# A change to a kernel

A Trainium2 kernel in raw Bass. Each change is traced through the code before it is run; then its result is given, and at the end why.

## The inputs

From the reference program:

~~~python
D_MODEL = 1024
BATCH = 1
SEQ = 256
DEPTH = 1
DEC_BATCH = 8
DEC_SEQ = 4
PAST_LEN = 1024
PAGE_SIZE = 128
NSA_HEADS = 8
NSA_KV_HEADS = 2
NSA_GROUP = NSA_HEADS // NSA_KV_HEADS
NSA_DH = 64
CMP_BLOCK = 32
CMP_STRIDE = 16
CMP_HIDDEN = 128
SLC_BLOCK = 64
SLC_TOPK = 16
WINDOW = 512
Q_BLOCK = 128
HG_HEADS = 4
HG_DK = 128
HG_DV = 128
HG_CHUNK = 64
N_EXPERTS = 32
TOP_K = 4
D_EXPERT = D_MODEL
SWIGLU_LIMIT = 7.0
SWIGLU_ALPHA = 1.702
EPS = 1e-6
NEG_INF = -1e30
FORCE_SCORE = 1e4
Q_W = NSA_HEADS * NSA_DH
KV_W = NSA_KV_HEADS * NSA_DH
NSA_GATE_W = 3 * NSA_HEADS
HG_QK_W = HG_HEADS * HG_DK
HG_V_W = HG_HEADS * HG_DV
SPLIT_SIZES = (Q_W, KV_W, KV_W, KV_W, KV_W, KV_W, KV_W, NSA_GATE_W, HG_QK_W, HG_QK_W, HG_V_W, HG_V_W, D_MODEL, D_MODEL)
IN_W = sum(SPLIT_SIZES)
kernel_name = 'nsa_hgrn2_gated_moe_decode_step'
~~~

The reference program's inputs, by name, type and shape:

~~~text
x_prompt: float32 [1, 256, 1024]
x_sample: float32 [8, 4, 1024]
c_prompt: float32 [1, 1024]
c_sample: float32 [8, 1024]
cache_cmp: float32 [1, 80, 128, 2, 2, 64]
cache_sel: float32 [1, 80, 128, 2, 2, 64]
state_win: float32 [1, 8, 512, 2, 2, 64]
state_hgrn: float32 [1, 8, 4, 128, 128]
page_table: int32 [8, 8]
w_ada: float32 [1, 1024, 6144]
b_ada: float32 [1, 6144]
norm_mix_pre: float32 [1, 1024]
norm_mix_post: float32 [1, 1024]
norm_ffn_pre: float32 [1, 1024]
norm_ffn_post: float32 [1, 1024]
w_in: float32 [1, 1024, 5400]
cmp_pe: float32 [1, 2, 32, 64]
cmp_w1: float32 [1, 2, 2048, 128]
cmp_w2: float32 [1, 2, 128, 64]
hg_lb_logits: float32 [2, 512]
hg_norm: float32 [1, 128]
w_branch_a: float32 [1, 512, 1024]
w_branch_b: float32 [1, 512, 1024]
w_out: float32 [1, 1024, 1024]
w_router: float32 [1, 1024, 32]
b_router: float32 [1, 32]
w_up: float32 [1, 32, 1024, 2048]
b_up: float32 [1, 32, 2048]
w_down: float32 [1, 32, 1024, 1024]
b_down: float32 [1, 32, 1024]
~~~

## The kernel

This version passes the check below. Parts that the changes do not touch are left out, as marked.

~~~python
from contextlib import ExitStack
import numpy as np
import concourse.bass as bass
from concourse import mybir
F32 = mybir.dt.float32
I32 = mybir.dt.int32
U32 = mybir.dt.uint32
ALU = mybir.AluOpType
ACT = mybir.ActivationFunctionType
AX = mybir.AxisListType.X
P = 128
D = 1024
KD = D // P
TP, NB, TS = 256, 8, 4
NS = NB * TS
PAST, PAGE = 1024, 128
NPG = PAST // PAGE
G, R, DH, H = 2, 4, 64, 8
WIN = 512
NCMP = PAST // 16 - 1
NCMP_P = TP // 16 - 1
HH, DK = 4, 128
E, TOPK = 32, 4
# ... lines 24 to 33 left out
ROWS = (P, P, NS)
SLOT = 64
# ... lines 36 to 86 left out
    at = np.arange(PAST)
    _put("ndsel", np.concatenate([-(qpos[:, None] - (8 * (at % P) + at // P)[None, :]), new], 1))
    at = np.arange(WIN)
    d = qpos[:, None] - (PAST - WIN + 4 * (at % P) + at // P)[None, :]
    _put("ndwin", np.concatenate([np.where(d < WIN, -d, FAR), new], 1))
    _put("ndcs", -(qpos[:, None] - (16 * np.arange(64)[None, :] + 31)))
    return np.concatenate(_cat, 1).astype(np.float32)
# ... lines 94 to 102 stand in the diff
    SLABS += [("a", _n), ("w", _n - 5)]
SLABS += [("a", 10), ("a", 11), ("w", NZ - 2), ("w", NZ - 1)]
FRONT = 6
# ... lines 106 to 113 left out
STEP_OF = {name: (sem, n + 1) for sem, names in STEPS.items() for n, name in enumerate(names)}
# ... lines 115 to 120 left out
        before = [s for s in after_ if s in todo]
# ... lines 122 to 164 left out
        for half in range(2):
# ... lines 166 to 173 left out
        for n, (s, (engine, us, before)) in enumerate(todo.items()):
# ... lines 175 to 180 left out
        engine, us, _ = todo.pop(s)
# ... lines 182 to 191 left out
ORDER = (2, 0, 1)
PIECES = 6 * E
def build(nc, A, O):
    with ExitStack() as ctx:
        arena_w = 53200
        arena = ctx.enter_context(nc.sbuf_tensor("arena", [P, arena_w], F32))
        banks = [ctx.enter_context(nc.psum_tensor(f"bank{i}", [P, 512], F32)) for i in range(8)]
        sems = {}
        def S(name):
            name = STEP_OF[name][0] if name in STEP_OF else name
            if name not in sems:
                sems[name] = ctx.enter_context(nc.semaphore(name))
            return sems[name]
        def after(eng, name):
            eng.wait_ge(S(name), STEP_OF[name][1])
# ... lines 207 to 212 left out
        def view(a, n, *shape):
            v = arena[:, a:a + n]
            if len(shape) == 2:
                v = v.rearrange("p (a b) -> p a b", b=shape[1])
            elif len(shape) == 3:
                v = v.rearrange("p (a b c) -> p a b c", b=shape[1], c=shape[2])
            elif len(shape) == 4:
                v = v.rearrange("p (a b c d) -> p a b c d", b=shape[1], c=shape[2], d=shape[3])
            return v
        ctab = take(CONST.shape[1])
        def C(name, rows=P, r0=0):
            o, w = CONSTS[name]
            return ctab[r0:r0 + rows, o:o + w]
        ident = C("ident")
# ... lines 227 to 230 left out
        gate_rows = take(2 * D, 2, D)
        mod_rows_at = place["at"]
        mod_rows = take(4 * D, 2, 2, D)
        ones = take(P)
        wr = take(KD * E, KD, E)
        br = take(E)
        tab = take(3 * E).bitcast(I32)
# ... lines 238 to 244 left out
        def tiny(n):
            a = sm["at"]
            sm["at"] = a + n
            assert sm["at"] <= 768
            return small[:, a:a + n]
        eps_t = tiny(1)
        ss = tiny(4)
        rt_ = tiny(4)
        rstd = tiny(4)
# ... lines 254 to 258 left out
        imp, impg, cand = tiny(32), tiny(32), tiny(32)
        lowest, dropj = tiny(2), tiny(2)
        dmask = tiny(32)
        pconst = tiny(2)
        hss, hrt, hrs = tiny(12), tiny(12), tiny(12)
        top8 = tiny(24).rearrange("p (a b) -> p a b", b=8)
        top8i = tiny(8)
        idxf = tiny(4)
        cntf = tiny(2)
        slot0 = tiny(3)
        sq2 = tiny(6).rearrange("p (a b) -> p a b", b=2)
        wst = tiny(1)
        wts = tiny(12).rearrange("p (a b) -> p a b", b=4)
        wsum, wrec, negtop = tiny(3), tiny(3), tiny(3)
# ... lines 273 to 278 stand in the diff
        gates = take(2 * KD * (TP + NS), NGATE, TP + NS)
        free0 = place["at"]
        kvT = view(n_t, 2 * 16 * 512, 2, 16, 512)
        c9 = view(n_t, D)
        sc32 = view(n_t + D, D)
        hT_at = n_t + 2 * 16 * 512
# ... lines 285 to 293 left out
        peT = view(misc + 10 * P + KD * 32 + 4 * P, 32)
        prow = view(misc + 10 * P + KD * 32 + 4 * P + 64, 2 * P, 2, P)
# ... lines 296 to 323 left out
        modd = internal("modd", (1 + NS, 4 * D))
# ... lines 325 to 329 left out
        def link(eng, key, ins):
            order[key] += 1
            ins.then_inc(S(f"own_{key}"), 1)
            eng.wait_ge(S(f"own_{key}"), order[key])
        fr = {"at": free0}
        def ftake(n, *shape):
            a = fr["at"]
            fr["at"] = a + n
            assert fr["at"] <= arena_w, fr["at"] - arena_w
            return view(a, n, *shape)
# ... lines 340 to 383 left out
        vm = ftake(NB * DK, NB, DK)
# ... lines 385 to 390 left out
        att_s = ftake(P, HH, NS)
        fr["at"] = work0
        wo_at = fr["at"]
# ... lines 394 to 399 stand in the diff
        lg = ftake(3 * E, 3, E)
        oneh = ftake(3 * 4 * E, 3, 4, E)
        mk = ftake(3 * E, 3, E)
        nchT = ftake(P)
        rank = ftake(3 * E, 3, E)
        slotb = ftake(E)
        roww = ftake(E)
# ... lines 407 to 414 stand in the diff
        xr_pairs = xr.rearrange("p (m t v) -> p m v t", m=2, v=2)
# ... lines 416 to 430 stand in the diff
        R_ = len(ring)
        xl = view(ring_at + 6 * 2 * D, 3 * D, 3, D)
        gate_last = view(ring_at + 8 * 2 * D, 2 * D, 2, D)
        bdown = view(ring_at + 9 * 2 * D, D)
        gath = view(ring_at + 10 * 2 * D, 9 * D, 9, D)
        onr = view(scr_at, 3 * 4 * E, 3, 4, E)
        val_at = CONSTS["chunk0"][0] + NCHUNK
        val = view(val_at, 3 * E, 3, E)
        assert val_at + 3 * E <= x_at - 2 * D
        wT = view(low, 3 * P)
        diag = view(low + 512, 4 * P, 4, P)
# ... lines 442 to 452 left out
        def _(sp):
            sp.dma_start(ctab[:, 0:FIRST], A["const"][:, 0:FIRST]).then_inc(S("ld_const0"), 16)
            sp.dma_start(pt8[0:NPG], A["page_table"].rearrange("b n -> n b"), allow_slow_non_contiguous=True).then_inc(S("ld_pt8"), 16)
            sp.dma_start(c9[0:1], A["c_prompt"]).then_inc(S("ld_c"), 16)
            sp.dma_start(c9[1:1 + NB], A["c_sample"]).then_inc(S("ld_c"), 16)
# ... lines 458 to 530 left out
            sp.dma_start(s0, A["state_hgrn"][0].rearrange("b h k v -> k (b h) v")).then_inc(S("ld_s0"), 16)
            sp.dma_start(O[8][0, 0].rearrange("h k v -> k h v"), state).then_inc(S("st_state"), 16)
# ... lines 533 to 537 left out
            def broadcast_rows(dst, col, name):
                sp.dma_start(dst[:, 0], modd[0:1, col:col + D].broadcast_to([P, D])).then_inc(S(name), 16)
                sp.dma_start(dst[0:NS, 1], modd[1:1 + NS, col:col + D]).then_inc(S(name), 16)
            def load_branch(k):
# ... lines 542 to 545 left out
                else:
                    sp.dma_start(wbr[k], A["w_branch_b"][0, P * (k - 4):P * (k - 4) + P]).then_inc(S("ld_wa"), 16)
# ... lines 548 to 553 left out
            for k in range(6, 8):
                load_branch(k)
            sp.wait_ge(S("s_state"), 8)
            sp.dma_start(O[9][0].rearrange("b h k v -> k (b h) v"), s0).then_inc(S("st_state"), 16)
# ... lines 558 to 563 stand in the diff
            w_up, w_down = A["w_up"][0], A["w_down"][0]
            def load_piece(n):
                e, q = n // 6, n % 6
                if q < 4:
                    src = w_up[e, 2 * P * q:2 * P * (q + 1)].rearrange("(p k) n -> p k n", k=2)
                    dst = ring[n % R_].rearrange("p (k n) -> p k n", k=2)
                else:
                    src = w_down[e, 4 * P * (q - 4):4 * P * (q - 3)].rearrange("(p k) n -> p k n", k=4)
                    dst = ring[n % R_].rearrange("p (k n) -> p k n", k=4)
                sp.dma_start(dst, src).then_inc(S(f"ld_piece{n % R_}"), 16)
            sp.wait_ge(S("mT"), KD)
# ... lines 575 to 592 stand in the diff
                e, q = (n - R_) // 6, (n - R_) % 6
                if q == 0:
                    until = sp.value_load(tab[0:1, 2 * E + e:2 * E + e + 1], min_val=0, max_val=CMAX - 1)
                sp.wait_ge(S("piece_used"), until * 12 + 2 * (q + 1))
# ... lines 597 to 601 left out
            sp.dma_start(bdown[0:E], A["b_down"][0]).then_inc(S("ld_bias"), 16)
# ... lines 603 to 616 left out
            sp.wait_ge(S("st_state"), 64)
        @block.tensor
        def _(pe):
# ... lines 620 to 629 left out
            nc.tensor.transpose(banks[4][:, 64:88], brow[0:24], ident[0:24, 0:24]).then_inc(S("peT_ps"), 1)
# ... lines 631 to 650 left out
            def position_terms():
                after(pe, "peT")
                pe.wait_ge(S("hT"), 3)
                for s in range(32):
                    for v in range(2):
                        half = slice(DH * v, DH * v + DH)
# ... lines 657 to 662 left out
            def convolve(g, first, past):
                for s in range(first, past):
                    for v in range(2):
                        half = slice(DH * v, DH * v + DH)
# ... lines 667 to 670 left out
            def modulation(i):
                n = SLABS[i][1]
                bank = banks[4 + n % 2] if n < FRONT else banks[7 * (n % 2)]
# ... lines 674 to 721 left out
            def compressed_scores():
# ... lines 723 to 735 left out
                for s in range(32):
                    for v in range(2):
                        half = slice(DH * v, DH * v + DH)
# ... lines 739 to 771 left out
            def window_keys(b):
# ... lines 773 to 776 left out
                bank = to_ring("win", b)
# ... lines 778 to 789 left out
            def selected_keys(b):
                pe.wait_ge(S(landed[b]), 32)
                for half in range(2):
                    bank = to_ring("sel", 2 * b + half)
# ... lines 794 to 899 left out
            for i in range(2):
                bank = to_ring("pq", 2 * i)
# ... lines 902 to 904 left out
                bank = to_ring("pq", 2 * i + 1)
# ... lines 906 to 937 left out
            def values_of(u):
# ... lines 939 to 943 left out
                for t in range(tiles):
                    for g in range(G):
                        if branch:
                            o = OFF[("vs", "vw")[branch - 1]] + DH * g
                            val = z[:, t, o:o + DH]
                        else:
                            val = vcb[0:NCMP_P, NB, DH * g:DH * g + DH]
# ... lines 951 to 1031 left out
            def new_states(first, past):
                for n in range(first, past):
                    h, half = n % HH, n // HH
# ... lines 1035 to 1075 left out
            for n in range(KD):
                if n >= 2:
                    pe.wait_ge(S("mT"), n - 1)
                a, b = banks[2 * (n % 2)], banks[2 * (n % 2) + 1]
                for k in range(4):
                    mm(a[:, 0:TP + NS], wbr[k][:, P * n:P * n + P], onT[:, k], start=k == 0, stop=k == 3)
# ... lines 1082 to 1087 stand in the diff
                for j in range(4):
# ... lines 1089 to 1136 stand in the diff
            pe.wait_ge(S("ld_bias"), 64)
            for e in range(E):
                before = pe.value_load(tab[0:1, E + e:E + e + 1], min_val=0, max_val=CMAX)
                upto = pe.value_load(tab[0:1, e:e + 1], min_val=1, max_val=CMAX)
                with pe.Fori(before, upto) as c:
                    pe.wait_ge(S("xcT"), c + 1)
# ... lines 1143 to 1146 left out
                    for q in range(8):
                        n = 6 * e + q // 2
                        if q % 2 == 0:
                            pe.wait_ge(S(f"ld_piece{n % R_}"), 16 * (n // R_) + 16)
# ... lines 1151 to 1212 left out
        def _(act):
            fn = nc.scalar.activation
# ... lines 1215 to 1285 left out
            def keys_out(what, b, half):
                bank = from_ring(what, b if what == "win" else 2 * b + half)
# ... lines 1288 to 1291 left out
            def probs_out(what, n, used):
                bank = from_ring(what, n)
# ... lines 1294 to 1323 left out
            for i in range(2):
                bank = from_ring("pq", 2 * i)
                fn(qT[:, :, P * i:P * i + P], bank[:].rearrange("p (r t) -> p r t", r=R), ACT.Copy, scale=0.125).then_inc(S("tr"), 1)
                bank = from_ring("pq", 2 * i + 1)
# ... lines 1328 to 1334 left out
            for n in range(2):
                bank = from_ring("out", n)
# ... lines 1337 to 1341 left out
            def exps_of(u):
# ... lines 1343 to 1345 left out
                for r in range(R):
                    at = R * (u % 2) + r
                    last = fn(sP[u % 2][:, r, 0:width], sP[u % 2][:, r, 0:width], ACT.Exp, bias=pr_max[:, at:at + 1],
                              accum_out=pr_sum[:, at:at + 1])
# ... lines 1350 to 1415 left out
            fn(sb_[:, 5], sb_[:, 0], ACT.Exp, scale=-1.0).then_inc(S("ebT"), 1)
# ... lines 1417 to 1420 left out
            fn(sb_[:, 6], sb_[:, 6], ACT.Exp).then_inc(S("kd_e"), 1)
# ... lines 1422 to 1427 left out
            act.wait_ge(S("o_ps"), 2 * HH + 1)
            for h in range(HH):
                last = nc.scalar.copy(oh_s[0:NS, h], banks[5][NS * h:NS * h + NS, 0:DK])
            last.then_inc(S("oh_cp"), 1)
            more_gates(2, len(LEFT))
            hgrn_rms(2, oh_s, osq_s)
            hgrn_out_a(2)
            def square_sums(n, i):
                r = ROWS[i]
                if i == 2:
                    act.wait_ge(S("out_ps"), 1)
                    for j in range(4):
                        last = nc.scalar.copy(orow[0:r, 256 * j:256 * j + 256], banks[5][32 * j:32 * j + 32, 0:256])
                    link(act, "act", last)
                    last = fn(scr[0:r], orow[0:r], ACT.Square, accum_out=sq2[0:r, i, 0:1])
                else:
                    for half in range(2):
                        act.wait_ge(S("out_ps"), 2 * n + half)
                        last = fn(scr[0:r, 512 * half:512 * half + 512], banks[(6, 2)[i] + half][:], ACT.Square,
                                  accum_out=sq2[0:r, i, half:half + 1])
                last.then_inc(S("sq2"), 1)
            def root(i, seq):
                r = ROWS[i]
                act.wait_ge(S("ss"), seq + 1)
                fn(rt_[0:r, i:i + 1], ss[0:r, i:i + 1], ACT.Sqrt, bias=eps_t[0:r], scale=1.0 / D).then_inc(S("rms"), 1)
            def squares_then_root(src, i, name, count):
                r = ROWS[i]
# ... lines 1455 to 1474 stand in the diff
            xcT_half = xcT.rearrange("p (s k) t -> p k s t", s=2)
            act.wait_ge(S("xcT_ps"), 1)
            nc.scalar.copy(xcT_half, by_half).then_inc(S("xcT"), 1)
            for i in ORDER:
                r = ROWS[i]
                last = fn(wts[0:r, i], top8[0:r, i, 0:4], ACT.Exp, bias=negtop[0:r, i:i + 1], accum_out=wsum[0:r, i:i + 1])
            last.then_inc(S("wexp"), 1)
            after(act, "tab")
            n_chunks = act.value_load(tab[0:1, E - 1:E], min_val=E, max_val=CMAX)
            with act.Fori(0, n_chunks) as c:
                act.wait_ge(S("gate"), c + 1)
                fn(sg, gt, ACT.Sigmoid, scale=1.702).then_inc(S("sig"), 1)
                act.wait_ge(S("xr_ps"), c + 2)
                nc.scalar.copy(xr, banks[5][:]).then_inc(S("xr"), 1)
                act.wait_ge(S("xcT_ps"), c + 2)
                nc.scalar.copy(xcT_half, by_half).then_inc(S("xcT"), 1)
                act.wait_ge(S("piece_used"), c * 12 + 12)
                act.wait_ge(S("st_yc"), c * 32)
                nc.scalar.copy(yc, banks[4][:]).then_inc(S("yc"), 1)
            after(act, "wT_ps")
            nc.scalar.copy(wT[0:E, 0:TP + NS], banks[5][0:E, 0:TP + NS]).then_inc(S("wT"), 1)
            act.wait_ge(S("st_yc"), n_chunks * 32)
            nc.scalar.copy(gathered, eps_t).then_inc(S("all_out"), 1)
            for n, i in enumerate(ORDER):
                r = ROWS[i]
                if i == 2:
                    after(act, "comb_ps")
                    for half in range(2):
# ... lines 1503 to 1509 stand in the diff
        def _(dve):
            V = nc.vector
            V.memset(sc32[0:32], 0.0).then_inc(S("zeroed"), 1)
            V.memset(ones, 1.0)
            V.memset(eps_t, EPS)
# ... lines 1515 to 1519 left out
            V.tensor_copy(pt_f[0:NPG], pt8[0:NPG]).then_inc(S("pt_f"), 1)
# ... lines 1521 to 1523 left out
            V.tensor_copy(idxu, idx_f).then_inc(S("idx"), 1)
            after(dve, "sct_ps")
            V.tensor_copy(scT, banks[7][:, 0:KD * 32].rearrange("p (k r) -> p k r", r=32)).then_inc(S("sct"), 1)
            after(dve, "peT_ps")
            V.tensor_copy(peT, banks[4][:, 0:32])
            V.tensor_copy(biasT, banks[4][:, 64:88]).then_inc(S("peT"), 1)
# ... lines 1530 to 1558 left out
                    V.tensor_copy(pconst, banks[7][:, 256:258]).then_inc(S("pconst"), 1)
# ... lines 1560 to 1581 left out
            V.tensor_copy(vcb[0:NCMP, 4:8], banks[5][0:NCMP, :].rearrange("p (b c) -> p b c", b=4)).then_inc(S("comp_v"), 1)
            link(dve, "dve", V.tensor_copy(ss[:, 3:4], eps_t))
            V.tensor_copy(ss[:, 3:4], eps_t).then_inc(S("affine"), 1)
# ... lines 1585 to 1595 left out
                V.tensor_copy(knT, banks[0][:, P:P + 2 * NS].rearrange("p (n t) -> p n t", n=2)).then_inc(S("sq"), 1)
# ... lines 1597 to 1626 left out
                V.tensor_tensor(imp3[:, :, 0:14], imp3[:, :, 0:14], sSc[:, :, 3:56:4], ALU.add).then_inc(S("imp"), 1)
# ... lines 1628 to 1652 left out
            V.tensor_copy(vcb[0:NCMP_P, 8], banks[5][0:NCMP_P, 160:160 + P]).then_inc(S("own_v"), 1)
# ... lines 1654 to 1657 left out
            V.tensor_tensor(mod[:, 6:8], mod[:, 6:8], wn[:, 4:6], ALU.mult).then_inc(S("mod_w"), 1)
# ... lines 1659 to 1703 left out
            V.tensor_tensor(lb, lb, oml, ALU.subtract).then_inc(S("lb_d"), 1)
# ... lines 1705 to 1752 left out
            V.tensor_scalar(hf2, hf2, -1.0, 1.0, ALU.mult, ALU.add).then_inc(S("hk"), 1)
# ... lines 1754 to 1796 left out
                V.tensor_tensor(att, banks[4][:, 0:P], C("tri"), ALU.mult).then_inc(S("att"), 1)
# ... lines 1798 to 1824 left out
            V.tensor_copy(ss[:, 3:4], eps_t).then_inc(S("s_free"), 1)
# ... lines 1826 to 1833 left out
            V.tensor_tensor(sb_[:, 6], sb_[:, 6], sb_[:, 2], ALU.mult).then_inc(S("s_kq"), 1)
# ... lines 1835 to 1849 left out
            for n in range(8):
                h, half = n % HH, n // HH
# ... lines 1852 to 1855 left out
            V.tensor_copy(ss[:, 3:4], eps_t).then_inc(S("onS"), 1)
            dve.wait_ge(S("gate_out"), NGATE)
            for n in range(KD):
# ... lines 1859 to 1862 left out
                V.tensor_tensor(mT[:, n], ga, gb, ALU.add).then_inc(S("mT"), 1)
            def root_taken(i, seq):
                r = ROWS[i]
                dve.wait_ge(S("rms"), seq + 1)
                link(dve, "dve", V.reciprocal(rstd[0:r, i:i + 1], rt_[0:r, i:i + 1]))
            def summed(i, n):
                r = ROWS[i]
                dve.wait_ge(S("sq2"), n)
                V.tensor_tensor(ss[0:r, i:i + 1], sq2[0:r, i, 0:1], sq2[0:r, i, 1:2], ALU.add).then_inc(S("ss"), 1)
            def residual(i, seq, halves, to, name, x=x, gate_rows=gate_rows):
                r = ROWS[i]
                root_taken(i, seq)
                for c, src in halves:
                    w = src.shape[-1]
                    last = V.scalar_tensor_tensor(to[0:r, c:c + w], src, rstd[0:r, i:i + 1], gate_rows[0:r, i // 2, c:c + w], ALU.mult, ALU.mult)
                link(dve, "dve", last)
# ... lines 1879 to 1932 stand in the diff
            link(dve, "dve", V.tensor_scalar(in_chunk[1], in_chunk[1], 0.0, None, ALU.max))
            link(dve, "dve", V.tensor_reduce(slot_of, in_chunk[1].rearrange("p (i k) c -> p i c k", k=4), AX, ALU.add))
            V.tensor_tensor(onr[:, 0:2], oneh[:, 0:2], C("dest")[:, 0:8].rearrange("p (i k) -> p i k", i=2).unsqueeze(3).broadcast_to([P, 2, 4, E]),
                            ALU.mult)
            link(dve, "dve", V.tensor_tensor(onr[0:NS, 2], oneh[0:NS, 2], C("dest")[0:NS, 8:12].unsqueeze(2).broadcast_to([NS, 4, E]), ALU.mult))
            V.tensor_reduce(val[:, 0:2], onr[:, 0:2].rearrange("p i k e -> p i e k"), AX, ALU.add)
            V.tensor_reduce(val[0:NS, 2], onr[0:NS, 2].rearrange("p k e -> p e k"), AX, ALU.add).then_inc(S("val"), 1)
# ... lines 1940 to 1951 left out
            V.tensor_scalar(wdiag, C("stack32"), wst, None, ALU.mult).then_inc(S("wdiag"), 1)
            def one_slot(c):
                V.tensor_tensor(oneslot, C("slot1").unsqueeze(1).broadcast_to([P, 3, SLOT]),
                                slot_of[:, :, c].broadcast_to([P, 3, SLOT]), ALU.is_equal).then_inc(S("oneslot"), 1)
# ... lines 1956 to 1977 left out
            last.then_inc(S("diag"), 1)
            dve.wait_ge(S("ld_gate"), 64)
            dve.wait_ge(S("ld_x"), 64)
            def weighted(i):
                after(dve, f"sum{i}")
                dve.wait_ge(S(f"ld_gath{i}"), 16)
                for v in range(2):
                    last = V.scalar_tensor_tensor(accr[:, i, 512 * v:512 * v + 512], gath[:, 4 * i + 2, 512 * v:512 * v + 512],
# ... lines 1986 to 1992 stand in the diff
            residual(0, 10, [(0, accr[:, 0])], accr[:, 0], "y2", xl, gate_last)
            residual(1, 11, [(0, accr[:, 1])], accr[:, 1], "y2", xl, gate_last)
        @block.gpsimd
        def _(pool):
            after(pool, "idx")
# ... lines 1998 to 2049 left out
~~~

## The check

Each version is built for the chip and then run in the instruction-level simulator with its race detector on. The run must end, and the outputs must be finite and agree with the reference within bounds. A version can fail by a data race, a semaphore race, a deadlock, NaN or inf, wrong values, a read of memory that it has not written, or a refusal by the build. The simulator fills memory that was never written with NaN and refuses most reads of bytes that still belong to an earlier tile. The race detector takes semaphore waits and drains, with what follows from them, as order. Queue order serves between TensorE's matmuls and transposes, except in the row-tile case below; on another engine it does not order a compute instruction's write after an earlier compute instruction's read, whatever the distance. It also counts as data races, when nothing orders them, two engines on one PSUM bank and 32-partition quadrant, reads included; two matmuls from different row tiles of one tiling mode into one bank and quadrant; and two Pool instructions in which different Q7 cores both read or both write the same 16 partitions, the cores being counted from each operand's start partition. A wait on an engine's compute instruction covers its earlier compute instructions. Most reads of SBUF or PSUM bytes last written under another tensor's name are refused, padding included.

## Change 1, to the kernel above

~~~diff
--- before.py
+++ after.py
@@ -94,9 +94,9 @@
 CONST = const_table()
 FIRST = 2 * P + 1
 STEPS = {
-    "pe_step": ('idx_ps', 'sct_ps', 'peT_ps', 'prow_ps', 'pconst_ps', 'modT_ps', 'comp_ps', 'sq_ps', 'own_ps', 'score_ps', 'own_part', 'own_pre', 'imp_ps', 'own_comp', 'cnt_ps', 'base_ps', 'wT_ps', 'comb_ps', 'sum0', 'sum1'),
+    "pe_step": ('idx_ps', 'sct_ps', 'peT_ps', 'prow_ps', 'pconst_ps', 'modT_ps', 'comp_ps', 'sq_ps', 'own_ps', 'score_ps', 'own_part', 'own_pre', 'imp_ps', 'own_comp', 'cpart', 'cfin', 'cnt_ps', 'base_ps', 'wT_ps', 'comb_ps', 'sum0', 'sum1'),
     "act_step": ('silu_c', 'comp_a', 'sg_gate', 'hf_sig', 'own_parts', 'own_a', 'lb', 'gl', 'wT', 'all_out'),
-    "dve_step": ('zeroed', 'pt_f', 'idx', 'sct', 'peT', 'prow', 'pconst', 'comp_v', 'affine', 'sq', 'own_T', 'imp', 'own_v', 'mod_w', 'lb_d', 'f', 'hk', 's_free', 's_kq', 'vm', 'onS', 'nch', 'tab', 'val', 'wdiag', 'diag'),
+    "dve_step": ('zeroed', 'pt_f', 'idx', 'sct', 'peT', 'prow', 'pconst', 'comp_v', 'affine', 'sq', 'own_T', 'imp', 'own_v', 'mod_w', 'lb_d', 'f', 'hk', 's_free', 's_kq', 'vm', 'onS', 'ccol', 'nch', 'tab', 'val', 'wdiag', 'diag'),
 }
 SLABS = [("a", n) for n in range(6)] + [("w", 0)]
 for _n in range(6, 10):
@@ -273,6 +273,9 @@
         rowf = tiny(12)
         gathered = tiny(1)
         pt_f, idx_f = tiny(NB), tiny(NB)
+        modc = tiny(16).rearrange("p (a k) -> p a k", a=2)
+        ccol, cvec = tiny(1), tiny(E)
+        wrs = tiny(KD * E).rearrange("p (k e) -> p k e", e=E)
         biasT = tiny(24)
         n_t = place["at"]
         z = take(3 * ZW, 3, ZW)
@@ -394,6 +397,7 @@
         ftake(8 * D)
         wo = [view(wo_at + D * k, D) for k in range(KD)]
         wbr = [view(n_t + ZW * (k // 3) + D * (k % 3), D) for k in range(6)] + [view(arena_w - D * (2 - k), D) for k in range(2)]
+        mT_at = fr["at"]
         mT = ftake(KD * 288, KD, 288)
         orow = ftake(D)
         fr["at"] = n_t + 3 * D
@@ -407,8 +411,14 @@
         scr_at = fr["at"]
         scr = ftake(D)
         scr2 = view(n_t + 2 * D, D)
+        ring_at = arena_w - 16 * 2 * D
         h2r = view(n_t, 3 * D, 3, D)
-        h2T = mT
+        early_at = ring_at + 3 * 4 * D
+        xT0 = view(early_at, D, KD, P)
+        hT2 = view(early_at + D, KD * NS, KD, NS)
+        xT1 = view(mT_at, D, KD, P)
+        partT = [view(early_at + D + KD * NS, P), orow[:, 0:P]]
+        assert hT_at <= early_at and early_at + D + KD * NS + P <= wo_at
         low = x_at + 2 * D
         gt, up, aT, yc, xr, sg = (view(low + 512 * i, 512) for i in range(6))
         up_fours = up.rearrange("p (t v) -> p v t", v=4)
@@ -416,15 +426,14 @@
         in_chunk = [view(low + 12 * NCHUNK * i, 12 * NCHUNK, 12, NCHUNK) for i in range(2)]
         spare = low + 6 * 512
         fr["at"] = spare + 2 * 2 * D
+        xcT = ftake(512, KD, SLOT)
         bias = ftake(512)
-        xcT = ftake(512, KD, SLOT)
         oneslot = ftake(3 * SLOT, 3, SLOT)
         slot_of = ftake(3 * NCHUNK, 3, NCHUNK)
         wdiag = ftake(NS)
         dense = ftake(3 * E, 3, E)
         assert fr["at"] <= mod_rows_at + 4 * D
         routed = n_t + 3 * D
-        ring_at = arena_w - 16 * 2 * D
         assert ring_at - routed >= 2 * D and ring_at + 7 * 2 * D <= wo_at and CONSTS["chunk0"][0] + NCHUNK <= x_at - 2 * D
         places = [ring_at + 4 * D * i for i in range(8)] + [x_at - 2 * D, spare]
         ring = [view(a, 4 * D) for a in places]
@@ -558,6 +567,9 @@
             sp.wait_ge(S("ohT_ps"), 3)
             broadcast_rows(mod_rows[:, 0], 2 * D, "ld_modr")
             broadcast_rows(mod_rows[:, 1], D, "ld_modr")
+            for a, col in enumerate((2 * D, D)):
+                sp.dma_start(modc[:, a], modd[0, col:col + D].rearrange("(k p) -> p k", p=P), allow_slow_non_contiguous=True
+                             ).then_inc(S("ld_modc"), 16)
             sp.wait_ge(S("st_state"), 32)
             sp.dma_start(arena[:, wo_at:wo_at + 8 * D].rearrange("p (k n) -> p k n", n=D),
                          A["w_out"][0].rearrange("(k p) n -> p k n", p=P)).then_inc(S("ld_wo"), 16)
@@ -575,18 +587,17 @@
             for n in range(R_):
                 if n == 3:
                     sp.wait_ge(S("out_ps"), 5)
+                    sp.wait_ge(S("h2"), 1)
+                    for r in range(4):
+                        sp.dma_start(bias[32 * r:32 * r + E], A["b_up"][0][:, 512 * r:512 * r + 512]).then_inc(S("ld_bias"), 16)
                 if n == 5:
-                    sp.wait_ge(S("y1"), 3)
+                    sp.wait_ge(S("y1"), 5)
                     sp.dma_start(xd[0:TP].rearrange("(i p) d -> p i d", p=P), x[:, 0:2]).then_inc(S("st_state"), 16)
                     sp.dma_start(xd[TP:TP + NS], x[0:NS, 2]).then_inc(S("st_state"), 16)
+                    sp.wait_ge(S("lg_ps"), 3)
+                if n == R_ - 2:
+                    sp.wait_ge(S("st_state"), 64)
                     sp.wait_ge(S("h2"), 3)
-                    for r in range(4):
-                        sp.dma_start(bias[32 * r:32 * r + E], A["b_up"][0][:, 512 * r:512 * r + 512]).then_inc(S("ld_bias"), 16)
-                    sp.wait_ge(S("lg_ps"), 3)
-                if n == 8:
-                    sp.wait_ge(S("st_state"), 64)
-                if n == R_ - 1:
-                    after(sp, "wdiag")
                 load_piece(n)
             after(sp, "tab")
             for n in range(R_, PIECES):
@@ -1082,6 +1093,58 @@
                 for k in range(4):
                     last = mm(b[:, 0:TP + NS], wbr[4 + k][:, P * n:P * n + P], ohT[:, k], start=k == 0, stop=k == 3)
                 last.then_inc(S("mrg_ps"), 1)
+            def shift_part():
+                pe.wait_ge(S("ld_modc"), 32)
+                pe.wait_ge(S("ld_wr"), 32)
+                for k in range(KD):
+                    q = 32 * (k % 4)
+                    last = mm(banks[4][q:q + 32, 0:1], wr[:, k], modc[:, 1, k:k + 1], start=k < 4, stop=k >= 4)
+                last.then_inc(S("cpart"), 1)
+            def out_rows(i, n, ks):
+                for k in ks:
+                    last = mm(banks[(6, 2)[i] + n][:], mT[:, k, P * i:P * i + P], wo[k][:, 512 * n:512 * n + 512],
+                              start=k == 0, stop=k == KD - 1)
+                if ks[-1] == KD - 1:
+                    last.then_inc(S("out_ps"), 1)
+            def sample_rows_T():
+                pe.wait_ge(S("h2"), 1)
+                for k in range(KD):
+                    last = nc.tensor.transpose(banks[0][:, NS * k:NS * k + NS], h2r[0:NS, 2, P * k:P * k + P], ident[0:NS, 0:NS])
+                last.then_inc(S("h2T_ps"), 1)
+            def sample_logits():
+                pe.wait_ge(S("h2T"), 1)
+                for k in range(KD):
+                    last = mm(banks[5][0:NS, 0:E], hT2[:, k], wr[:, k], start=k == 0, stop=k == KD - 1)
+                last.then_inc(S("lg_ps"), 1)
+            def x_half_T(i, half):
+                bank = banks[((6, 7), (0, 6))[i][half]]
+                pe.wait_ge(S("y1"), 2 + 2 * i + half)
+                for k in range(4):
+                    last = nc.tensor.transpose(bank[:, P * k:P * k + P], x[:, i, 512 * half + P * k:512 * half + P * k + P], ident)
+                last.then_inc(S("h2T_ps"), 1)
+            def logit_parts(i, half):
+                pe.wait_ge(S("h2T"), 2 + 2 * i + half)
+                after(pe, "ccol")
+                for q in range(4):
+                    last = mm(banks[(7, 5)[i]][32 * q:32 * q + 32, 0:P], wrs[:, 4 * half + q], (xT0, xT1)[i][:, 4 * half + q],
+                              start=half == 0, stop=half == 1)
+                if half:
+                    last.then_inc(S("part_ps"), 1)
+            def logits(i):
+                pe.wait_ge(S("part"), i + 1)
+                mm(banks[(7, 5)[i]][:, P:P + E], partT[i], C("stack32"), start=True, stop=True).then_inc(S("lg_ps"), 1)
+            def count(n):
+                i = ORDER[n]
+                pe.wait_ge(S("mk"), n + 1)
+                return mm(banks[1][0:E, 0:1], mk[0:ROWS[i], i], ones[0:ROWS[i], 0:1], start=n == 0, stop=n == 2)
+            def ranks(n):
+                i = ORDER[n]
+                r = ROWS[i]
+                last = mm(banks[4][0:r, E * i:E * i + E], C("stri", r)[:, 0:r], mk[0:r, i], start=True, stop=n == 0)
+                for v in ORDER[:n]:
+                    last = mm(banks[4][0:r, E * i:E * i + E], ones[0:ROWS[v], 0:r], mk[0:ROWS[v], v], start=False, stop=v == ORDER[n - 1])
+                return last
+            shift_part()
             pe.wait_ge(S("ld_wo"), 16)
             pe.wait_ge(S("mT"), KD)
             for k in range(KD):
@@ -1089,48 +1152,48 @@
                     last = mm(banks[5][32 * j:32 * j + 32, 0:256], mT[:, k, TP:TP + NS], wo[k][:, 256 * j:256 * j + 256],
                               start=k == 0, stop=k == KD - 1)
             last.then_inc(S("out_ps"), 1)
-            for i in range(2):
-                for n in range(2):
-                    for k in range(KD):
-                        last = mm(banks[(6, 2)[i] + n][:], mT[:, k, P * i:P * i + P], wo[k][:, 512 * n:512 * n + 512],
-                                  start=k == 0, stop=k == KD - 1)
-                    last.then_inc(S("out_ps"), 1)
-            for n, i in enumerate(ORDER):
-                r = ROWS[i]
-                pe.wait_ge(S("h2"), n + 1)
-                for k in range(KD):
-                    last = nc.tensor.transpose(banks[((6, 7), (0, 4), (0, 4))[i][k // 4]][:, (k % 4) * P:(k % 4) * P + r],
-                                               h2r[0:r, i, P * k:P * k + P], ident[0:r, 0:r])
-                last.then_inc(S("h2T_ps"), 1)
-                pe.wait_ge(S("h2T"), n + 1)
-                pe.wait_ge(S("ld_wr"), 32)
-                for k in range(KD):
-                    last = mm(banks[(5, 2, 1)[i]][0:r, 0:E], h2T[:, k, P * i:P * i + r], wr[:, k], start=k == 0, stop=k == KD - 1)
-                last.then_inc(S("lg_ps"), 1)
-            for n, i in enumerate(ORDER):
-                pe.wait_ge(S("mk"), n + 1)
-                last = mm(banks[1][0:E, 0:1], mk[0:ROWS[i], i], ones[0:ROWS[i], 0:1], start=n == 0, stop=n == 2)
-            last.then_inc(S("cnt_ps"), 1)
-            for n, i in enumerate(ORDER):
-                r = ROWS[i]
-                mm(banks[3][0:r, E * i:E * i + E], C("stri", r)[:, 0:r], mk[0:r, i], start=True, stop=n == 0)
-                for v in ORDER[:n]:
-                    mm(banks[3][0:r, E * i:E * i + E], ones[0:ROWS[v], 0:r], mk[0:ROWS[v], v], start=False, stop=v == ORDER[n - 1])
-            after(pe, "nch")
-            mm(banks[3][:, 3 * E:4 * E], nchT[0:E], C("stri", E)[:, 0:E], start=True, stop=True)
-            mm(banks[3][:, 4 * E:5 * E], nchT[0:E], C("tri", E)[:, 0:E], start=True, stop=True).then_inc(S("base_ps"), 1)
-            def dispatch():
-                for i in range(3):
+            after(pe, "ccol")
+            mm(banks[4][:, P:P + E], ccol.broadcast_to([P, P]), C("stack32"), start=True, stop=True).then_inc(S("cfin"), 1)
+            out_rows(0, 0, range(KD))
+            out_rows(0, 1, range(KD))
+            out_rows(1, 0, range(KD))
+            sample_rows_T()
+            x_half_T(0, 0)
+            x_half_T(0, 1)
+            out_rows(1, 1, range(4))
+            sample_logits()
+            logit_parts(0, 0)
+            logit_parts(0, 1)
+            out_rows(1, 1, range(4, 6))
+            logits(0)
+            out_rows(1, 1, range(6, KD))
+            for n in range(2):
+                count(n)
+                ranks(n)
+            x_half_T(1, 0)
+            x_half_T(1, 1)
+            logit_parts(1, 0)
+            logit_parts(1, 1)
+            logits(1)
+            count(2).then_inc(S("cnt_ps"), 1)
+            ranks(2).then_inc(S("rank_ps"), 1)
+            def dispatch(first=False):
+                for n, i in enumerate(ORDER):
+                    if first and n == 2:
+                        pe.wait_ge(S("h2"), 3)
                     for s in range(2):
                         last = mm(banks[5][SLOT * s:SLOT * s + SLOT, :], oneslot[0:ROWS[i], i], h2r[0:ROWS[i], i, 512 * s:512 * s + 512],
-                                  start=i == 0, stop=i == 2)
+                                  start=n == 0, stop=n == 2)
                 last.then_inc(S("xr_ps"), 1)
             def chunk_T():
                 for k in range(4):
                     last = nc.tensor.transpose(banks[2][:, P * k:P * k + P], xr_pairs[:, k // 2, k % 2], ident)
                 last.then_inc(S("xcT_ps"), 1)
             pe.wait_ge(S("oneslot"), 1)
-            dispatch()
+            dispatch(True)
+            after(pe, "nch")
+            mm(banks[4][:, 3 * E:4 * E], nchT[0:E], C("stri", E)[:, 0:E], start=True, stop=True)
+            mm(banks[4][:, 4 * E:5 * E], nchT[0:E], C("tri", E)[:, 0:E], start=True, stop=True).then_inc(S("base_ps"), 1)
             pe.wait_ge(S("xr"), 1)
             chunk_T()
             after(pe, "tab")
@@ -1455,20 +1518,33 @@
                 act.wait_ge(S(name), count)
                 link(act, "act", fn(scr[0:r], src, ACT.Square, accum_out=ss[0:r, i:i + 1]))
                 fn(rt_[0:r, i:i + 1], ss[0:r, i:i + 1], ACT.Sqrt, bias=eps_t[0:r], scale=1.0 / D).then_inc(S("rms"), 1)
-            def rows_T_out(n, i):
-                act.wait_ge(S("h2T_ps"), n + 1)
-                for v in range(2):
-                    last = nc.scalar.copy(h2T[:, 4 * v:4 * v + 4, P * i:P * i + ROWS[i]],
-                                          banks[((6, 7), (0, 4), (0, 4))[i][v]][:].rearrange("p (k t) -> p k t", k=4)[:, :, 0:ROWS[i]])
-                last.then_inc(S("h2T"), 1)
-            for n, i in enumerate(ORDER):
-                square_sums(n, i)
-                root(i, 3 + n)
-                if n == 2:
-                    rows_T_out(0, 2)
-                squares_then_root(x[0:ROWS[i], i], i, "y1", n + 1)
-            rows_T_out(1, 0)
-            rows_T_out(2, 1)
+            def x_squares(i):
+                for half in range(2):
+                    act.wait_ge(S("y1"), 2 + 2 * i + half)
+                    last = fn(scr[:, 512 * half:512 * half + 512], x[:, i, 512 * half:512 * half + 512], ACT.Square,
+                              accum_out=sq2[:, i, half:half + 1])
+                last.then_inc(S("sq2"), 1)
+            def part_out(i):
+                act.wait_ge(S("part_ps"), i + 1)
+                nc.scalar.copy(partT[i], banks[(7, 5)[i]][:, 0:P]).then_inc(S("part"), 1)
+            square_sums(0, 2)
+            root(2, 3)
+            squares_then_root(x[0:NS, 2], 2, "y1", 1)
+            square_sums(1, 0)
+            root(0, 4)
+            x_squares(0)
+            root(0, 5)
+            act.wait_ge(S("h2T_ps"), 1)
+            nc.scalar.copy(hT2, banks[0][:, 0:KD * NS].rearrange("p (k t) -> p k t", t=NS)).then_inc(S("h2T"), 1)
+            for half in range(2):
+                act.wait_ge(S("h2T_ps"), 2 + half)
+                nc.scalar.copy(xT0[:, 4 * half:4 * half + 4], banks[6 + half][:].rearrange("p (k t) -> p k t", t=P)).then_inc(S("h2T"), 1)
+            part_out(0)
+            square_sums(2, 1)
+            root(1, 6)
+            x_squares(1)
+            root(1, 7)
+            part_out(1)
             act.wait_ge(S("xr_ps"), 1)
             nc.scalar.copy(xr, banks[5][:]).then_inc(S("xr"), 1)
             by_half = banks[2][:].rearrange("p (k s t) -> p k s t", s=2, t=SLOT)
@@ -1503,7 +1579,7 @@
                         last = fn(scr[0:r, 512 * half:512 * half + 512], banks[6 + half][0:r, :], ACT.Square,
                                   accum_out=sq2[0:r, i, half:half + 1])
                     last.then_inc(S("sq2"), 1)
-                    root(i, 6)
+                    root(i, 8)
                 else:
                     squares_then_root(accr[0:r, i], i, "acc", n)
         @block.vector
@@ -1879,54 +1955,99 @@
                 V.tensor_tensor(x[0:r, i], x[0:r, i], to[0:r], ALU.add).then_inc(S(name), 1)
             def chosen(i):
                 r = ROWS[i]
-                link(dve, "dve", V.tensor_tensor(lg[0:r, i], banks[(5, 2, 1)[i]][0:r, 0:E], br[0:r], ALU.add))
+                if i == 2:
+                    link(dve, "dve", V.tensor_tensor(lg[0:r, i], banks[5][0:r, 0:E], br[0:r], ALU.add))
+                else:
+                    link(dve, "dve", V.scalar_tensor_tensor(lg[:, i], banks[(7, 5)[i]][:, P:P + E], rstd[:, i:i + 1], cvec, ALU.mult, ALU.add))
                 link(dve, "dve", V.max(top8[0:r, i], lg[0:r, i]))
                 link(dve, "dve", V.max_index(top8i[0:r].bitcast(U32), top8[0:r, i], lg[0:r, i]))
-                V.tensor_scalar(negtop[0:r, i:i + 1], top8[0:r, i, 0:1], -1.0, None, ALU.mult)
                 link(dve, "dve", V.tensor_copy(idxf[0:r], top8i[0:r, 0:4].bitcast(U32)))
-                for k in range(4):
-                    last = V.tensor_scalar(oneh[0:r, i, k], C("iota")[0:r], idxf[0:r, k:k + 1], None, ALU.is_equal)
-                link(dve, "dve", last)
+                link(dve, "dve", V.tensor_tensor(oneh[0:r, i], C("iota")[0:r].unsqueeze(1).broadcast_to([r, 4, E]),
+                                                 idxf[0:r].unsqueeze(2).broadcast_to([r, 4, E]), ALU.is_equal))
                 V.tensor_reduce(mk[0:r, i], oneh[0:r, i].rearrange("p k e -> p e k"), AX, ALU.add).then_inc(S("mk"), 1)
+            def gated_half(i, half):
+                at = slice(512 * half, 512 * half + 512)
+                dve.wait_ge(S("out_ps"), 2 + 2 * i + half)
+                return V.tensor_tensor(orow[:, at], banks[(6, 2)[i] + half][:], gate_rows[:, 0, at], ALU.mult)
+            def added_halves(i, seq):
+                root_taken(i, seq)
+                for half in range(2):
+                    at = slice(512 * half, 512 * half + 512)
+                    V.scalar_tensor_tensor(x[:, i, at], orow[:, at], rstd[:, i:i + 1], x[:, i, at], ALU.mult, ALU.add).then_inc(S("y1"), 1)
+            def scaled(i):
+                r = ROWS[i]
+                link(dve, "dve", V.scalar_tensor_tensor(h2r[0:r, i], x[0:r, i], rstd[0:r, i:i + 1], mod_rows[0:r, 0, i // 2],
+                                                        ALU.mult, ALU.mult))
+            def shifted(i):
+                r = ROWS[i]
+                V.tensor_tensor(h2r[0:r, i], h2r[0:r, i], mod_rows[0:r, 1, i // 2], ALU.add).then_inc(S("h2"), 1)
+            after(dve, "cpart")
+            V.tensor_copy(ccol, banks[4][:, 0:1])
+            dve.wait_ge(S("ld_modc"), 32)
+            V.tensor_tensor(wrs, wr, modc[:, 0].unsqueeze(2).broadcast_to([P, KD, E]), ALU.mult).then_inc(S("ccol"), 1)
+            V.memset(slot0, 0.0)
             dve.wait_ge(S("ld_gate"), 32)
             dve.wait_ge(S("ld_modr"), 64)
-            for n, i in enumerate(ORDER):
-                r, ps = ROWS[i], i // 2
-                summed(i, n + 1)
-                if i == 2:
-                    residual(i, 3 + 2 * n, [(0, orow[0:r])], orow, "y1")
-                else:
-                    residual(i, 3 + 2 * n, [(512 * v, banks[(6, 2)[i] + v][:]) for v in range(2)], orow, "y1")
-                root_taken(i, 4 + 2 * n)
-                link(dve, "dve", V.scalar_tensor_tensor(h2r[0:r, i], x[0:r, i], rstd[0:r, i:i + 1], mod_rows[0:r, 0, ps],
-                                                        ALU.mult, ALU.mult))
-                V.tensor_tensor(h2r[0:r, i], h2r[0:r, i], mod_rows[0:r, 1, ps], ALU.add).then_inc(S("h2"), 1)
-            for n, i in enumerate(ORDER):
-                dve.wait_ge(S("lg_ps"), n + 1)
-                chosen(i)
+            summed(2, 1)
+            residual(2, 3, [(0, orow[0:NS])], orow, "y1")
+            root_taken(2, 4)
+            after(dve, "cfin")
+            V.tensor_tensor(cvec, banks[4][:, P:P + E], br, ALU.add)
+            scaled(2)
+            shifted(2)
+            gated_half(0, 0)
+            gated_half(0, 1)
+            summed(0, 2)
+            added_halves(0, 5)
+            summed(0, 3)
+            root_taken(0, 6)
+            scaled(0)
+            shifted(0)
+            dve.wait_ge(S("h2"), 2)
+            gated_half(1, 0)
+            dve.wait_ge(S("lg_ps"), 1)
+            chosen(2)
+            dve.wait_ge(S("lg_ps"), 2)
+            chosen(0)
+            gated_half(1, 1)
+            summed(1, 4)
+            added_halves(1, 7)
+            for half in range(2):
+                dve.wait_ge(S("h2T_ps"), 4 + half)
+                V.tensor_copy(xT1[:, 4 * half:4 * half + 4], banks[(0, 6)[half]][:].rearrange("p (k t) -> p k t", t=P)).then_inc(S("h2T"), 1)
+            summed(1, 5)
+            root_taken(1, 8)
+            dve.wait_ge(S("lg_ps"), 3)
+            chosen(1)
+            scaled(1)
+            dve.wait_ge(S("rank_ps"), 1)
+            V.scalar_tensor_tensor(slot0[:, 0:2], banks[4][:, 0:2 * E].rearrange("p (i e) -> p i e", e=E)[:, :, 0], 1.0, mk[:, 0:2, 0],
+                                   ALU.add, ALU.mult)
+            link(dve, "dve", V.scalar_tensor_tensor(slot0[0:NS, 2:3], banks[4][0:NS, 2 * E:2 * E + 1], 1.0, mk[0:NS, 2, 0:1], ALU.add, ALU.mult))
+            V.tensor_tensor(oneslot, C("slot1").unsqueeze(1).broadcast_to([P, 3, SLOT]),
+                            slot0.unsqueeze(2).broadcast_to([P, 3, SLOT]), ALU.is_equal).then_inc(S("oneslot"), 1)
+            shifted(1)
             after(dve, "cnt_ps")
             link(dve, "dve", V.tensor_copy(cntf[0:E, 0:1], banks[1][0:E, 0:1]))
             link(dve, "dve", V.tensor_scalar(roww[0:E, 0:JMAX - 1], C("iota")[0:E, 1:JMAX], float(SLOT), cntf[0:E, 0:1], ALU.mult, ALU.is_lt))
             link(dve, "dve", V.tensor_reduce(cntf[0:E, 1:2], roww[0:E, 0:JMAX - 1], AX, ALU.add))
             V.tensor_scalar(nchT[0:E], cntf[0:E, 1:2].broadcast_to([E, P]), 1.0, None, ALU.add).then_inc(S("nch"), 1)
             after(dve, "base_ps")
-            link(dve, "dve", V.tensor_scalar(slotb, banks[3][:, 3 * E:4 * E], float(SLOT), None, ALU.mult))
-            V.tensor_tensor(rank[:, 0:2], banks[3][:, 0:2 * E].rearrange("p (i e) -> p i e", e=E),
+            V.tensor_copy(tab[0:1, 0:E], banks[4][0:1, 4 * E:5 * E])
+            V.tensor_scalar(tab[0:1, 2 * E:3 * E], banks[4][0:1, 4 * E:5 * E], -1.0, None, ALU.add)
+            V.tensor_copy(tab[0:1, E:2 * E], banks[4][0:1, 3 * E:4 * E]).then_inc(S("tab"), 1)
+            link(dve, "dve", V.tensor_scalar(slotb, banks[4][:, 3 * E:4 * E], float(SLOT), None, ALU.mult))
+            V.tensor_tensor(rank[:, 0:2], banks[4][:, 0:2 * E].rearrange("p (i e) -> p i e", e=E),
                             slotb.unsqueeze(1).broadcast_to([P, 2, E]), ALU.add)
-            link(dve, "dve", V.tensor_tensor(rank[0:NS, 2], banks[3][0:NS, 2 * E:3 * E], slotb[0:NS], ALU.add))
+            link(dve, "dve", V.tensor_tensor(rank[0:NS, 2], banks[4][0:NS, 2 * E:3 * E], slotb[0:NS], ALU.add))
             V.tensor_tensor(onr[:, 0:2], oneh[:, 0:2], rank[:, 0:2].unsqueeze(2).broadcast_to([P, 2, 4, E]), ALU.mult)
             link(dve, "dve", V.tensor_tensor(onr[0:NS, 2], oneh[0:NS, 2], rank[0:NS, 2].unsqueeze(1).broadcast_to([NS, 4, E]), ALU.mult))
             V.tensor_reduce(rowf[:, 0:8], onr[:, 0:2].rearrange("p i k e -> p (i k) e"), AX, ALU.add)
             link(dve, "dve", V.tensor_reduce(rowf[0:NS, 8:12], onr[0:NS, 2], AX, ALU.add))
+            for i in range(3):
+                V.tensor_scalar(negtop[0:ROWS[i], i:i + 1], top8[0:ROWS[i], i, 0:1], -1.0, None, ALU.mult)
+            link(dve, "dve", V.tensor_copy(wst[0:1], eps_t[0:1]))
             dve.wait_ge(S("st_state"), 64)
-            link(dve, "dve", V.tensor_scalar(in_chunk[0][:, :, 0], rowf, 1.0, None, ALU.add))
-            link(dve, "dve", V.scalar_tensor_tensor(in_chunk[1][:, :, 0], in_chunk[0][:, :, 0], SLOT + 0.5, in_chunk[0][:, :, 0], ALU.is_lt, ALU.mult))
-            link(dve, "dve", V.tensor_reduce(slot0, in_chunk[1][:, :, 0].rearrange("p (i k) -> p i k", k=4), AX, ALU.add))
-            V.tensor_tensor(oneslot, C("slot1").unsqueeze(1).broadcast_to([P, 3, SLOT]),
-                            slot0.unsqueeze(2).broadcast_to([P, 3, SLOT]), ALU.is_equal).then_inc(S("oneslot"), 1)
-            V.tensor_copy(tab[0:1, 0:E], banks[3][0:1, 4 * E:5 * E])
-            V.tensor_scalar(tab[0:1, 2 * E:3 * E], banks[3][0:1, 4 * E:5 * E], -1.0, None, ALU.add)
-            V.tensor_copy(tab[0:1, E:2 * E], banks[3][0:1, 3 * E:4 * E]).then_inc(S("tab"), 1)
             link(dve, "dve", V.tensor_tensor(in_chunk[0], rowf.unsqueeze(2).broadcast_to([P, 12, NCHUNK]),
                                              C("chunk0").unsqueeze(1).broadcast_to([P, 12, NCHUNK]), ALU.subtract))
             link(dve, "dve", V.scalar_tensor_tensor(in_chunk[1], in_chunk[0], SLOT + 0.5, in_chunk[0], ALU.is_lt, ALU.mult))
@@ -1986,7 +2107,7 @@
                                                   wts[:, i, 2:3], banks[2 * i + v][:], ALU.mult, ALU.add)
                 link(dve, "dve", last)
                 V.scalar_tensor_tensor(accr[:, i], gath[:, 4 * i + 3], wts[:, i, 3:4], accr[:, i], ALU.mult, ALU.add).then_inc(S("acc"), 1)
-            summed(2, 4)
+            summed(2, 6)
             residual(2, 9, [(512 * v, banks[6 + v][0:NS, :]) for v in range(2)], scr2, "y2", xl, gate_last)
             weighted(0)
             weighted(1)
~~~

### Trace

1. The diff, hunk by hunk.
   - STEPS: adds `cpart`, `cfin` on PE and `ccol` on DVE.
   - `tiny`: adds `modc`, `ccol`, `cvec`, `wrs`.
   - Views: `h2T` goes; `xT0`, `hT2`, `xT1` (over `mT`) and `partT` arrive; `xcT` and `bias` swap places.
   - SP: two `modc` loads (`ld_modc`), the bias load moved to n == 3, `y1` raised to 5, new waits at n == 5 and `R_ - 2`.
   - PE: helpers using banks 0, 1, 2, 3, 4, 5, 6, 7; semaphores `h2T_ps`, `part_ps`, `lg_ps`, `rank_ps`, `cnt_ps`.
   - ACT: `x_squares`, `part_out`, and copies incrementing `h2T`.
   - DVE: reordered chain, `wrs`, `cvec`, `xT1` copies, early `oneslot`.
   - Final counts: `root(i, 8)` and `summed(2, 6)`.

2. STEPS order. On PE, `cpart` and `cfin` are issued after the merge loop and before `cnt_ps`, and `base_ps` comes after `cnt_ps`. On DVE, `ccol` follows `onS` and precedes `nch`, and `tab` precedes `val`. Tuple order equals issue order.

3. Tiny space. The new items take 16 + 1 + 32 + 256 = 305 words. The other printed items take 305 as well, `biasT` included, giving 610 of 768. Lines 254 to 258 are left out, so the total cannot be formed.

4. Shift term. `shift_part` sends k = 0..3 to quadrants 0, 32, 64, 96 with `start=k < 4`; k = 4..7 accumulate in the same quadrants. Does one start clear another group? The Trainium skill's PSUM page says that a start clears the bank only in the quadrants written, so the four groups stay apart. DVE waits `cpart`, copies `ccol` and builds `wrs`. PE waits `ccol` before writing `banks[4][:, P:P + E]`, so the bank is handed over both ways. `modc` is loaded by two DMAs, 32 counts, awaited by PE and DVE.

5. Counts of `ss` and `rms`. `sq2` increments are sample 1, block 0 output 2, block 0 x 3, block 1 output 4, block 1 x 5; the DVE `summed` calls use exactly these numbers, and the last is 6. The `rms` sequence is 3, 4, 5, 6, 7, 8, then 9, 10, 11 at the end. `root` uses `ss` sequences 3 to 8, with the sample's second root feeding `rms` alone: by `ss`, `root(2, 3)` asks for 4 and `root(0, 4)` for 5, and the sample's x squares bypass `ss`. These agree.

6. `out_ps` and `y1`. `out_ps` is 1 for the sample, then 2, 3, 4, 5. `gated_half(1, 0)` asks for 4, `gated_half(1, 1)` for 5, `square_sums(2, 1)` for 4 and 5. `y1` is 1, then 2, 3, then 4, 5; `x_half_T` asks 2 + 2i + half, the same numbers. No stall arises here.

7. Bank 6 and 7 before the transposes. `x_half_T(0, 0)` overwrites bank 6 after `y1` 2. That increment follows both `gated_half(0, ·)` reads and `summed(0, 2)`, which waited for the ACT squares. The output rows in both banks are finished with, so the overwrite is ordered.

8. The count `h2T`, incremented by ACT and DVE. ACT gives 1 for `hT2` from bank 0, 2 for `banks[6 + 0]`, 3 for `banks[6 + 1]`. DVE gives 4 and 5 after `h2T_ps` 4 and 5, which PE issues only after `logits(0)`, itself behind ACT's `part`. The two engines' increments cannot cross.

9. Bank 7 around the first logit parts. The lines are:
   - `bank = banks[((6, 7), (0, 6))[i][half]]`, so i = 0, half = 1 puts the second transposed half in bank 7.
   - ACT: `nc.scalar.copy(xT0[:, 4 * half:4 * half + 4], banks[6 + half][:]...)`, so half 1 reads all 512 columns of bank 7 and then raises `h2T` to 3.
   - PE: `pe.wait_ge(S("h2T"), 2 + 2 * i + half)` then `mm(banks[(7, 5)[i]][32 * q:32 * q + 32, 0:P], ...)`.

   Is bank 7 free when `logit_parts(0, 0)` writes it? With i = 0 and half = 0 the wait is `h2T` >= 2. That value says bank 6 has been copied and nothing about bank 7. The target is `(7, 5)[0]`, bank 7, columns 0 to 127, all four quadrants.

10. Search for another order. After `x_half_T(0, 1)` PE runs `out_rows(1, 1, range(4))`, with no wait, then `sample_logits`, waiting `h2T` 1, then `logit_parts(0, 0)`, waiting `h2T` 2 and `ccol`. `ccol` was raised before the sample residual. None of these follows ACT's half 1 copy; the first wait that does is `logit_parts(0, 1)` with 3, after the four writes. A wait on an engine's compute instruction covers its earlier compute instructions, and the half 1 copy is later than the increment to 2. The ACT read of bank 7 and the PE writes of it are therefore unordered, in the same bank and quadrants. Timing favours an overlap too: ACT begins the half 1 copy next after the increment that releases PE. The PSUM page states that TensorE writing while ScalarE reads one bank and quadrant raises a collision; even without overlap the k = 4 block of `xT0` could be overwritten before it is copied.

11. Block 1 for comparison. Its transposes use banks 0 and 6, its parts bank 5. Bank 5's sample logits are read by `chosen(2)`, which precedes the DVE increment to 4. That side is ordered; the fault is confined to block 0.

12. Bank 4 later. `ranks(0)` follows `mk` 1, after the DVE read of `cvec`'s source. DVE reads slots after `rank_ps`; PE writes the base columns after `nch`, later on DVE than those reads. Bank 1's count has start at n = 0 and stop at n = 2, with no other group between.

13. Reuse of SBUF. `xT1` overlays `mT`: DVE writes it after `h2T_ps` 4, which PE issues after the last `out_rows`, so every `mT` read has finished. `partT[1]` overlays `orow`: ACT writes it after `part_ps` 2, which follows both `xT1` halves on DVE, hence the `orow` reads in `added_halves(1, 7)`. `early_at` lies at the fourth ring place, and SP holds n == 3 only for `out_ps` 5 and `h2` 1; the first early place is at `ring_at + 3 * 4 * D`. PE's `out_ps` 5 follows `logits(0)` in its queue, so the readers of `xT0`, `hT2` and `partT[0]` are complete by then.

14. Forecast. One fault stands, and it does not depend on left-out lines: the bank 7 write by `logit_parts(0, 0)` against ACT's read of the second half, with a wait one count short of covering it. It occurs on every schedule as a missing order, ahead of any wrong value reaching an output. The waits show no cycle and the visible space does not force a refusal. The expected report is a data race, a PSUM conflict on bank 7.

Verdict before the run: it fails with a data race (chance of passing: 4 in 100).

### Result

The version failed with a data race.

~~~text
PsumBankConflict: PSUM bank conflict (core 0): DVE READ(bank6) and the earlier Activation READ(bank6) both use PSUM bank 6, partitions 0-31, and nothing orders them: the earlier instruction is Activation instruction #279 and engine DVE is only synchronized with Activation instructions through #278.
Prior Instruction I-8299 : ACT Activation wait:S[out_ps]>=2 out=[dt.float32@arena_set+19119:[[53200, 128], [1, 512]], dt.float32@arena_set+14777:[[53200, 128], [1, 1]]] in=[dt.float32@bank6_set:[[512, 128], [1, 512]], 0, 1, 0] func=ActivationFunctionType.Square 
Current Instruction I-9157 : DVE TensorTensor wait:S[out_ps]>=2 out=[dt.float32@arena_set+47119:[[53200, 128], [1, 512]]] in=[dt.float32@bank6_set:[[512, 128], [1, 512]], dt.float32@arena_set+7583:[[53200, 128], [1, 512]]] op=AluOpType.mult 
~~~

## Trying a fix

ACT I-8299 is `square_sums(1, 0)` reading bank 6; DVE I-9157 is `gated_half(0, 0)` reading it too. Both wait only `out_ps` >= 2, and DVE knows ACT through #278, not #279. The change put `gated_half` before `summed`, whose `sq2` wait had ordered these reads. Banks 7, 2 and 3 share the slip. The products must follow `summed(0, 2)` and `summed(1, 4)`; they still need no root.
Two further missing orders are mended. Steps 9 and 10 found `logit_parts(0, 0)` writing bank 7 at `h2T` 2; it needs 3. ACT's Exp reads `negtop` after `xcT_ps` 1, which covers DVE only through `nch`, but the moved `negtop` loop follows `base_ps`; it belongs before `rank_ps`.

~~~diff
--- before.py
+++ after.py
@@ -1124,5 +1124,5 @@
                 last.then_inc(S("h2T_ps"), 1)
             def logit_parts(i, half):
-                pe.wait_ge(S("h2T"), 2 + 2 * i + half)
+                pe.wait_ge(S("h2T"), max(3, 2 + 2 * i + half))
                 after(pe, "ccol")
                 for q in range(4):
@@ -1996,7 +1996,7 @@
             scaled(2)
             shifted(2)
+            summed(0, 2)
             gated_half(0, 0)
             gated_half(0, 1)
-            summed(0, 2)
             added_halves(0, 5)
             summed(0, 3)
@@ -2005,11 +2005,11 @@
             shifted(0)
             dve.wait_ge(S("h2"), 2)
-            gated_half(1, 0)
             dve.wait_ge(S("lg_ps"), 1)
             chosen(2)
             dve.wait_ge(S("lg_ps"), 2)
             chosen(0)
+            summed(1, 4)
+            gated_half(1, 0)
             gated_half(1, 1)
-            summed(1, 4)
             added_halves(1, 7)
             for half in range(2):
@@ -2021,4 +2021,6 @@
             chosen(1)
             scaled(1)
+            for i in range(3):
+                V.tensor_scalar(negtop[0:ROWS[i], i:i + 1], top8[0:ROWS[i], i, 0:1], -1.0, None, ALU.mult)
             dve.wait_ge(S("rank_ps"), 1)
             V.scalar_tensor_tensor(slot0[:, 0:2], banks[4][:, 0:2 * E].rearrange("p (i e) -> p i e", e=E)[:, :, 0], 1.0, mk[:, 0:2, 0],
@@ -2045,6 +2047,4 @@
             V.tensor_reduce(rowf[:, 0:8], onr[:, 0:2].rearrange("p i k e -> p (i k) e"), AX, ALU.add)
             link(dve, "dve", V.tensor_reduce(rowf[0:NS, 8:12], onr[0:NS, 2], AX, ALU.add))
-            for i in range(3):
-                V.tensor_scalar(negtop[0:ROWS[i], i:i + 1], top8[0:ROWS[i], i, 0:1], -1.0, None, ALU.mult)
             link(dve, "dve", V.tensor_copy(wst[0:1], eps_t[0:1]))
             dve.wait_ge(S("st_state"), 64)
~~~

`sq2` 2 and 4 now stand between ACT's squares and DVE's products; `h2T` 3 frees bank 7; `negtop` precedes `oneslot` and `nch`, which ACT's Exp follows. No count or space changes. The wait for `sq2` 4 needs `out_ps` 5, which PE reaches without `mk`, so no cycle arises. The remaining risk is SBUF overlap resting on left-out lines: the early `bias` load, the early region and the dropped `wdiag` wait. Chance of passing: 70 in 100.

The patched version passed the check.

The pass bears out the patch as a whole; it was not run on a chip, and no run tested the `h2T` or `negtop` hunk alone. It cures the fault, giving up the overlap of DVE's products with ACT's squares and `gated_half(1, 0)` ahead of `chosen(2)`. "The products must follow" is too strong: holding ACT's reads behind DVE's would order them too. "It belongs before `rank_ps`" is too strong as well: any place after `chosen(1)` and before `nch` would serve. "No count or space changes" holds for the increments and the space only: `logit_parts(0, 0)` now waits for `h2T` 3 in place of 2.

## Why change 1 failed

The deciding rule is in the check's list and the Trainium skill's PSUM page: two engines on one bank and quadrant conflict, reads included. Before the change, `summed(i, n + 1)` preceded `residual`, so its `sq2` wait kept DVE's reads behind ACT's. The page measures ScalarE and VectorE reads together raising `PSUM_COLLISION` with mostly wrong data, so on a chip an overlap would be expected to spoil the reads; this version was not run there.

The trace in hindsight. The outcome was reached by a cause other than the reported one: steps 9 and 10 decided on bank 7, where PE may write parts while ACT still copies. The message reports bank 6, read by ACT and DVE.

Step 14 is false. "One fault stands": by the code there are at least three, since the bank 6 pair and the `negtop` read stand beside bank 7. "a PSUM conflict on bank 7": the report is bank 6.

Step 1 is wrong on one point, "new waits at n == 5": `lg_ps` 3 stood there before. The new SP waits are `h2` 1 at n == 3 and `h2` 3 at `R_ - 2`, the latter moved from n == 5.

Step 6 listed both engines' equal `out_ps` values for block 1, 4 and 5, but asked only about a stall; step 7 checked only the later overwrite. Step 11's "the fault is confined to block 0" holds for the bank 7 fault alone: `gated_half(1, ·)` and `square_sums(2, 1)` share banks 2 and 3 unordered.

No step followed the move of `negtop` out of `chosen` to its reader on ACT. The bank 7 and `negtop` faults follow from the code; the failing run does not show them, and the patched version has neither.

To carry over. When a change moves an engine's access to a PSUM bank, look for an order, either way round, against every other engine's access to the same bank and quadrant, reads against reads included. The producer's count alone does not order two consumers; look for the wait that the old order supplied.
